# A change to a kernel

A Trainium2 kernel in Tile. Each change is traced through the code before it is run; then its result is given, and at the end why.

## The inputs

From the reference program:

~~~python
D_MODEL = 1024
BATCH = 1
SEQ = 1024
DEPTH = 1
D_MIX = D_MODEL
SSM_WIDTH = D_MIX // 2
SSM_GROUP = 16
SSM_GROUPS = SSM_WIDTH // SSM_GROUP
SSM_STATE = 64
MLA_HEADS = 4
QK_NOPE = 128
QK_ROPE = 64
QK_DIM = QK_NOPE + QK_ROPE
V_HEAD = 128
MLA_WIDTH = MLA_HEADS * V_HEAD
Q_LORA = 256
KV_LORA = 128
PLE_DIM = 256
ROPE_THETA = 10000.0
Q_BLOCK = 128
LN_EPS = 1e-5
RMS_EPS = 1e-6
DT_MIN = 1e-3
DT_MAX = 1e-1
MAX_POS_OFFSET = 4096
DEEPNORM_ALPHA = (2 * DEPTH) ** 0.25
DEEPNORM_BETA = (8 * DEPTH) ** -0.25
IN_SPLITS = (SSM_WIDTH, SSM_WIDTH, Q_LORA, KV_LORA, QK_ROPE, MLA_WIDTH)
D_IN = sum(IN_SPLITS)
IN_SPLIT_POINTS = tuple(int(v) for v in np.cumsum(IN_SPLITS)[:-1])
HEAD_DIM = 64
N_ATTN_HEADS = 8
N_HGRN_HEADS = 8
ATTN_WIDTH = N_ATTN_HEADS * HEAD_DIM
HGRN_WIDTH = N_HGRN_HEADS * HEAD_DIM
MIX_WIDTH = ATTN_WIDTH + HGRN_WIDTH
IN_PROJ_WIDTH = 3 * ATTN_WIDTH + 4 * HGRN_WIDTH
DILATED_CONFIGS = ((128, 1), (512, 4), (2048, 16))
ATTN_BLOCK = 128
N_GROUPS = 4
def setup_inputs(seed=0):
    out = dict(first_inputs(seed))
    for name, value in second_inputs(seed + 1).items():
        if name != "x":
            out[name + "_2"] = value
    return out
def setup_inputs(seed=0):
    import zlib
    import numpy as np
    out = dict(_drawn_inputs(seed))
    spreads = {}
    factors = {'a_re': 64.0,
     'a_im': 29.0,
     'log_dt': 35.136,
     'b_re': 38.728,
     'b_im': 39.672,
     'c_re': 37.576,
     'c_im': 44.536,
     'b_glu': 34.328,
     'q_norm_g': 8.0,
     'kv_norm_g': 5.37,
     'hgrn_gamma_2': 3.729,
     'b_group_2': 6.288,
     'b_router_2': 6.043}
    for name, (base, spread) in spreads.items():
        noise = np.random.default_rng([zlib.crc32(name.encode()), seed]).standard_normal(out[name].shape)
        drawn = base * np.exp(spread * noise) if base else spread * noise
        out[name] = __import__('jax').numpy.asarray(drawn.astype(out[name].dtype))
    for name, factor in factors.items():
        out[name] = (out[name] * factor).astype(out[name].dtype)
    return out
~~~

## The kernel

This version passes the check below. Parts that the changes do not touch are left out, as marked.

~~~python
import itertools
import math
from contextlib import ExitStack
import numpy as np
import concourse.bass as bass
import concourse.bacc as bacc
import concourse.tile as tile
from concourse import mybir
FT = mybir.dt.float32
FR = mybir.dt.float32r
I32 = mybir.dt.int32
AF = mybir.ActivationFunctionType
OP = mybir.AluOpType
AX = mybir.AxisListType
PSUM = bass.MemoryType.PSUM
DRAM = bass.MemoryType.DRAM
S = 1024
D = 1024
NT = 8
# ... lines 20 to 26 left out
C2 = float(np.float32(np.round((TWO_PI - C1) * 2 ** 20) / 2 ** 20))
C3 = float(np.float32(TWO_PI - C1 - C2))
PI_LO = 3.1415925
NEG = -1.0e30
WN = 256
# ... lines 32 to 42 left out
def constants():
    c = {}
    p = np.arange(128)
    cst = np.zeros((128, 256), np.float32)
    cst[:, 0:NTAU] = np.array(TAUS, np.float32)
    cst[:, 17] = np.where(p < 64, 1.0, -1.0)
    cst[:, 18] = np.array(INV_FREQ, np.float32)[p % 32]
    cst[:, 19] = np.where((p // 32) % 2 == 0, -1.0, 1.0)
    cst[:, 20] = 1.0
    cst[:, 32:160] = p.astype(np.float32)
    cst[:, 160] = p
    c["cst"] = cst
    sq = np.zeros((3, 128, 128), np.float32)
    sq[0] = np.eye(128)
    sq[1] = np.where(p[None, :] > p[:, None], NEG, 0.0)
    sq[2] = (p[:, None] < p[None, :])
    c["sq"] = sq
    cst[:, 21] = p < 64
# ... lines 61 to 68 stand in the diff
    mult = ((dist <= 128).astype(np.int64) + ((dist % 4 == 0) & (dist <= 512)) + (dist % 16 == 0))
    lnm = np.where((dist >= 0) & (mult > 0), np.log(np.maximum(mult, 1)), 0.0)
    slopes = 2.0 ** -np.arange(1, 9)
    tab = -slopes[:, None, None] * dist + lnm
    c["alibi"] = np.where((dist >= 0) & (mult > 0), tab, NEG).astype(np.float32)
# ... lines 74 to 76 left out
def bcast_rows(ap, n, parts=128):
    return bass.AP(tensor=ap.tensor, offset=ap.offset, ap=[[0, parts], [1, n]])
class Ctx:
    def __init__(self, tc, I, dbg=None):
        self.tc, self.nc, self.I = tc, tc.nc, I
        self.dbg_out = dbg or {}
        self.es = ExitStack()
        P = lambda **k: self.es.enter_context(tc.tile_pool(**k))
        self.con = P(name="con", bufs=1)
        self.small = P(name="small", bufs=3)
        self.dram = P(name="dram", bufs=1, space=DRAM)
        self.esw = ExitStack()
        self.wp = self.esw.enter_context(tc.tile_pool(name="wp", bufs=8))
        self.es_ps = ExitStack()
        nc = self.nc
        self.cst = self.con.tile([128, 256], FT, name="cst")
        nc.sync.dma_start(self.cst, I["cst"])
# ... lines 94 to 96 left out
    def pool(self, es, name, bufs=1):
# ... lines 98 to 102 left out
    def psum(self, **bufs):
        self.es_ps.close()
        self.es_ps = ExitStack()
        self.pp = {n: self.es_ps.enter_context(self.tc.tile_pool(name="ps" + n, bufs=b, space=PSUM, reuse_waits="tile"))
                   for n, b in bufs.items()}
    def psum_tile(self, tag, shape, dt=FT):
        return self.pp[tag].tile(list(shape), dt, name="ps" + tag)
    def ps(self, shape=(128, 512), dt=FT):
        return self.psum_tile("G", shape, dt)
    def sm(self, shape, dt=FT, name="sm"):
        return self.small.tile(list(shape), dt, name=name)
    def evac(self, dst, src):
        self.flip ^= 1
        if self.flip:
            self.nc.scalar.activation(dst, src, AF.Copy)
        else:
            self.nc.vector.tensor_copy(dst, src)
    def split(self, h, l, src, scale=None):
        nc = self.nc
        if scale is None:
            nc.scalar.activation(h, src, AF.Copy)
            nc.vector.tensor_sub(l, src, f32(h))
        else:
            if isinstance(scale, float):
                nc.scalar.activation(h, src, AF.Copy, scale=scale)
            else:
                nc.scalar.activation(h, src, AF.Identity, scale=scale)
            nc.vector.scalar_tensor_tensor(l, src, scale, f32(h), op0=OP.mult, op1=OP.subtract)
    def wload(self, segs, nk, pj):
        nc = self.nc
        out = []
        n = sum(s.shape[1] for s in segs)
        for kp in range(nk // 2):
            raw = self.wp.tile([128, 2, WN], FT, name="wraw", bufs=2)
            o = 0
            for s in segs:
                w = s.shape[1]
                v = (s.rearrange("(p j) n -> p j n", j=nk) if pj
                     else s.rearrange("(j p) n -> p j n", p=128))
                nc.sync.dma_start(raw[:, :, o:o + w], v[:, 2 * kp:2 * kp + 2, :])
# ... lines 143 to 145 left out
            self.split(h[:, :, :n], l[:, :, :n], raw[:, :, :n])
            out += [(h[:, 0, :n], l[:, 0, :n]), (h[:, 1, :n], l[:, 1, :n])]
        return out
    def mm3(self, ps, a, b, first, last):
# ... lines 150 to 153 left out
        mm(ps, al, bh, start=False, stop=last)
# ... lines 155 to 158 left out
    def rsqrt(self, dst, v):
        nc = self.nc
        n = v.shape[1]
# ... lines 162 to 164 left out
        nc.vector.tensor_scalar(y, t, -1.0, float(0x5F3759DF), op0=OP.mult, op1=OP.add)
        hv = self.sm([128, n], FT, name="rs_h")
        nc.vector.tensor_scalar(hv, v, -0.5, None, op0=OP.mult)
        cur = y.bitcast(FT)
        for i in range(3):
            a = self.sm([128, n], FT, name="rs_a")
            nc.vector.tensor_mul(a, cur, cur)
            b = self.sm([128, n], FT, name="rs_b")
            nc.vector.tensor_mul(b, a, hv)
            o = dst if i == 2 else self.sm([128, n], FT, name="rs_o")
            nc.vector.scalar_tensor_tensor(o, b, 1.5, cur, op0=OP.add, op1=OP.mult)
            cur = o
    def transpose8(self, x, pj, dst, scale=None):
        for q in range(2):
            ps = self.psum_tile("T", [128, 4, 128])
            for i in range(4):
                j = 4 * q + i
                src = x[:, j::8] if pj else x[:, j * 128:(j + 1) * 128]
                self.nc.tensor.transpose(ps[:, i, :], src, self.ident)
            h, l = dst(q)
            if scale is None:
                self.split(h, l, ps)
            else:
                for i in range(4):
                    self.split(h[:, i], l[:, i], ps[:, i], scale=scale(4 * q + i))
    def sincos(self, pool, ang, n, sin_t, cos_t, name, extra=None, r=None):
        nc = self.nc
        k = pool.tile([128, n], FT, name=name + "k", bufs=1)
        src = ang
        if extra is not None:
            nc.vector.tensor_add(k, ang, extra)
            src = k
        nc.vector.tensor_scalar(k, src, 1.0 / TWO_PI, MAGIC, op0=OP.mult, op1=OP.add)
# ... lines 198 to 208 left out
        if cos_t is not None:
            nc.scalar.activation(k, r, AF.Sin, scale=0.5)
# ... lines 211 to 213 left out
    def exp(self, pool, dst, x):
        nc = self.nc
        n = x.shape[1]
# ... lines 217 to 223 left out
        nc.scalar.activation(r, r, AF.Tanh, scale=0.5)
# ... lines 225 to 230 left out
        nc.vector.tensor_mul(dst, r, ki.bitcast(FT))
def block1(c):
    tc, nc, I = c.tc, c.nc, c.I
    d = c.dram
    d_xln = c.d_xln = d.tile([S, D], FT, name="d_xln")
# ... lines 236 to 238 left out
    c.psum(G=4, T=4)
# ... lines 240 to 244 left out
    xp = c.pool(es1, "xT")
# ... lines 246 to 252 left out
    with ExitStack() as es:
        pp = c.pool(es, "p0")
        X = [pp.tile([128, D], FT, name=f"x{m}") for m in range(NT)]
# ... lines 256 to 261 left out
        for m0 in range(0, NT, 2):
            for m, (mb, r) in zip((m0, m0 + 1), ln_stats(c, X[m0:m0 + 2])):
                ms = slice(m * 128, (m + 1) * 128)
# ... lines 265 to 278 left out
    def silu2(dst, ps, n):
        th = stage.tile([128, 512], FT, name="th", bufs=1)
# ... lines 281 to 299 left out
    gate = lambda o, ps: silu2(o, ps, 512)
# ... lines 301 to 312 left out
def ln_stats(c, X):
# ... lines 314 to 316 left out
    for i, x in enumerate(X):
        st = c.sm([128, 2, 6], name="bst")
# ... lines 319 to 328 left out
def glu(c, p):
    nc, I = c.nc, c.I
    d_ys = c.d_ys = c.dram.tile([512, S], FT, name="d_ys")
    yh = p.tile([128, 4, S], FR, name="yh")
    yl = p.tile([128, 4, S], FR, name="yl")
# ... lines 334 to 343 left out
    for mb in range(4):
        for h in range(2):
# ... lines 346 to 352 left out
            th = p.tile([128, 512], FT, name="th", bufs=2)
# ... lines 354 to 360 left out
def mla(c, ym, ess):
    tc, nc, I = c.tc, c.nc, c.I
# ... lines 363 to 431 left out
        c.psum(G=3, T=3, P=2)
# ... lines 433 to 446 left out
    def project(h):
        u = I["w_uq"][:, h * 192:(h + 1) * 192]
        wq = c.wload([u, u[:, 128:192]], 2, False)
        raw = c.wp.tile([128, 2, WN], FT, name="wraw", bufs=2)
# ... lines 451 to 487 left out
    def attention(h):
# ... lines 489 to 520 left out
        for qb in range(NT + 1):
            cur = None
            if qb < NT:
                cur = scores(qb)
# ... lines 525 to 532 left out
                    y = p.tile([128, 512], FT, name="yo", bufs=2)
# ... lines 534 to 536 left out
    for _ in project(0):
        pass
    c.psum(G=1, SC=2, T=2, PO=1)
# ... lines 540 to 545 left out
def out_ple(c, ym, esy):
    tc, nc, I = c.tc, c.nc, c.I
    d_x1 = c.d_x1 = c.dram.tile([S, D], FT, name="d_x1")
    c.psum(G=4, T=4)
# ... lines 550 to 599 left out
    for m2 in range(4):
# ... lines 601 to 607 left out
        ms = slice(m2 * 256, m2 * 256 + 256)
        c.split(pTh[:, :, ms], pTl[:, :, ms], ps.rearrange("p k i n -> p k (i n)"))
    c.hT = []
    def step(m, n, w):
        ms = slice(m * 128, (m + 1) * 128)
# ... lines 613 to 617 left out
        th = q.tile([128, 256], FT, name="th", bufs=2)
        nc.scalar.activation(th, psa, AF.Tanh, scale=0.5)
        nc.vector.scalar_tensor_tensor(th, th, 1.0, psb, op0=OP.add, op1=OP.mult)
# ... lines 621 to 626 left out
    for m in range(NT):
        step(m, 2, w[0])
        step(m, 3, w[1])
        if m % 2:
            c.hT.append(alloc_aT())
            final = ln_stats(c, u[m - 1:m + 1])
            for mm, (mb, r) in zip((m - 1, m), final):
                x = u[mm]
                ms = slice(mm * 128, (mm + 1) * 128)
# ... lines 636 to 643 left out
def rms_transposed(c, q, X, dst, g):
    nc = c.nc
    ss = c.sm([128, 2], name="rss")
    for i, x in enumerate(X):
        junk = q.tile([128, D], FT, name="junk")
        nc.scalar.activation(junk, x, AF.Square, accum_out=ss[:, i:i + 1])
# ... lines 650 to 656 left out
def s5_prep(c, es):
    nc, I = c.nc, c.I
# ... lines 659 to 669 left out
    with ExitStack() as es2:
# ... lines 671 to 684 left out
        for isb, dsts in ((True, (B1, B2)), (False, (t["CA"], t["CB"]))):
# ... lines 686 to 691 left out
            for o, dst in enumerate(dsts):
                ps = c.psum_tile("T", [128, GC, GR])
                for ch in range(GC):
                    src = tl[:, o:o + 2, :, ch] if isb else tl[:, ch, o:o + 2, :]
# ... lines 696 to 745 left out
        for dst, a, b, op in ((t["KB"], B1, B2, OP.subtract), (t["KS"], B2, B1, OP.add)):
# ... lines 747 to 756 left out
        for b in range(8):
# ... lines 758 to 763 left out
            st = p.tile([128, 4, 128], FT, name="st", bufs=1)
# ... lines 765 to 770 left out
def s5_groups(c, es, xs):
    nc, I, t = c.nc, c.I, c.s5
# ... lines 773 to 787 left out
        eng.tensor_tensor(dst, dst, tmp, op=op)
    for b in range(8):
# ... lines 790 to 806 left out
        for i, xp in enumerate((X1p, X2p)):
# ... lines 808 to 817 left out
        R = wp.tile([GC, 4, 8, GC], FT, name="R", bufs=1)
# ... lines 819 to 864 left out
        nc.scalar.activation(v2, v, AF.Square, scale=math.sqrt(0.044715))
        nc.vector.scalar_tensor_tensor(f4(v2), f4(v2), 1.0, f4(v), op0=OP.add, op1=OP.mult)
        nc.scalar.activation(v2, v2, AF.Tanh, scale=math.sqrt(2.0 / math.pi))
# ... lines 868 to 870 left out
def weave(*streams, first=False):
    st = [[g, t, 0.0] for g, t in streams]
    lead = st[0]
    while st and not (first and lead not in st):
# ... lines 875 to 890 left out
def block2(c):
    tc, nc, I = c.tc, c.nc, c.I
# ... lines 893 to 895 left out
    c.psum(G=3, T=2, SC=1, PO=1)
# ... lines 897 to 905 left out
    th = c.sm([128, 4], name="lbt")
    nc.vector.tensor_sub(th, lb[:, 0], lb[:, 1])
    nc.scalar.activation(th, th, AF.Tanh, scale=0.5)
# ... lines 909 to 913 left out
    tok = lambda kk, m: tuple(a[:, kk, (m % 2) * 128:(m % 2) * 128 + 128] for a in c.hT[m // 2])
# ... lines 915 to 917 left out
    QK, V, G, FQ = {}, {}, {}, {}
# ... lines 919 to 931 left out
        nc.scalar.activation(t, ps, AF.Tanh, scale=0.5)
        nc.vector.scalar_tensor_tensor(dst, t, 1.0, ps, op0=OP.add, op1=OP.mult)
# ... lines 934 to 979 left out
        for _ in seq(*gens):
# ... lines 981 to 1029 left out
def dilated(c, p, b, qk, v, d_oa):
    nc = c.nc
    QS, KH, KL = qk
    T = []
    for j in range(2):
        T.append(p.tile([128, S], FT, name="alibi", bufs=2))
        nc.sync.dma_start(T[j], c.I["alibi"][2 * b + j])
    def scores(qb, j):
# ... lines 1038 to 1046 left out
        nc.vector.tensor_tensor_reduce(out=e[:, :L], in0=sc[:, :L], in1=T[j][:, S - L:], scale=1.0,
                                       scalar=NEG, op0=OP.add, op1=OP.max, accum_out=mx)
# ... lines 1049 to 1051 left out
        nc.scalar.activation(e[:, :L], e[:, :L], AF.Exp, bias=nm, scale=1.0, accum_out=l)
# ... lines 1053 to 1078 left out
    for qb in range(NT):
        ed = []
        for j in range(2):
            ed.append(scores(qb, j))
# ... lines 1083 to 1100 left out
def hgrn_front(c, p, b, half, tf, q2):
# ... lines 1102 to 1113 left out
    last = P[:, 31::32]
    c32 = lambda a: a.rearrange("p (c t) -> p c t", t=32)
    nc.vector.tensor_tensor(c32(f), c32(key), last[:, :, None].to_broadcast([128, 16, 32]), op=OP.mult)
    return key, P, R, qi, f, last
def hgrn_pair(c, p, b, vi, FQ, g2, d_yh, ready):
# ... lines 1119 to 1124 left out
    for half in range(2):
        hs = slice(half * 512, half * 512 + 512)
        ahead(b, half)
        key, P, R, qi, ke, last = ready[b, half]
# ... lines 1129 to 1135 left out
        nc.scalar.activation(c.dec[:, :, 1:], last[:, None, 1:].to_broadcast([128, 64, 15]), AF.Copy)
        yield 0.9
        pa = [c.psum_tile("T", [128, 4, 128]) for j in range(2)]
        for m in range(4):
            ms = slice(m * 128, m * 128 + 128)
            for j in range(2):
                a = slice(64 * j, 64 * j + 64)
                nc.tensor.matmul(pa[j][:, m, :], key[a, ms], qi[a, ms], start=True, stop=True)
# ... lines 1144 to 1154 left out
        nc.scalar.activation(Sc.rearrange("p v c -> p c v"), pd, AF.Copy)
        if prev is not None:
            nc.vector.scalar_tensor_tensor(Sc[:, :, 0], prev[:, :, 15], last[:, 0:1], Sc[:, :, 0], op0=OP.mult, op1=OP.add)
# ... lines 1158 to 1162 left out
        for m in range(4):
# ... lines 1164 to 1168 left out
            for cc in cs:
                st = prev[:, :, 15] if cc == 0 else Sc[:, :, cc - 1]
                for j in range(2):
                    a = slice(64 * j, 64 * j + 64)
                    nc.tensor.matmul(po[a, cc * 32:cc * 32 + 32], st[a], qi[a, cc * 32:cc * 32 + 32],
# ... lines 1174 to 1176 left out
        nc.scalar.activation(oh, po, AF.Copy)
        c.dbg("hgrn2x", oh, lambda o: o[b * 128:(b + 1) * 128, hs])
        nc.scalar.activation(sq, po, AF.Square)
        yield 2.5
        pss = c.psum_tile("T", [128, 4, 2])
        for m in range(4):
            nc.tensor.matmul(pss[:, m, :], sq[:, m * 128:m * 128 + 128], c.cst[:, 21:23], start=True, stop=True)
# ... lines 1184 to 1198 left out
            c.split(c.y3[0][:, hs], c.y3[1][:, hs], oh)
        yield 0.9
def finish2(c, last, esb, esm0, m0, mixed, d_yh):
    tc, nc, I = c.tc, c.nc, c.I
    d_h2 = c.d_h2 = c.dram.tile([S, D], FT, name="d_h2")
# ... lines 1204 to 1210 stand in the diff
    W = I["w_out_2"]
    ns = [slice(n * 256, n * 256 + 256) for n in range(4)]
    w = [c.wload([W[0:512, s]], 4, False) for s in ns]
    y3 = c.y3 = [c.xp.tile([128, S], FR, name="y3" + q) for q in "hl"]
    stage = itertools.cycle(y3)
    mix = m0, mixed(mp, range(2, 8), lambda n: f32(next(stage))[:, :n])
    for m in range(NT):
        nc.sync.dma_start(x2[m], c.d_x1[m * 128:(m + 1) * 128, :])
    def attn_part():
        for tiles, parts in mix:
            for n in range(4):
                for i, m in enumerate(tiles):
                    ms = slice(i * 128, i * 128 + 128)
                    ps = c.ps((128, 256))
                    c.gemm(ps, [(tuple(a[:, kk, ms] for a in parts), w[n][kk]) for kk in range(4)])
                    nc.vector.scalar_tensor_tensor(x2[m][:, ns[n]], ps, c.arr[:, m:m + 1], x2[m][:, ns[n]],
# ... lines 1227 to 1229 left out
    last = seq(last[0], last[1]())
    weave((last, 30.0), (rest, 41.6), first=True)
# ... lines 1232 to 1235 left out
    yh, yl = (p.tile([128, 3, S], FR, name=n) for n in ("myh", "myl"))
    for j in range(3):
        for hs in (slice(0, 512), slice(512, 1024)):
            f = p.tile([128, 512], FT, name="yhf", bufs=2)
            nc.sync.dma_start(f, d_yh[j * 128:(j + 1) * 128, hs])
            c.split(yh[:, j, hs], yl[:, j, hs], f)
    wh = [c.wload([W[512:1024, s]], 4, False) for s in ns]
    for _ in rest:
# ... lines 1244 to 1247 left out
    c.rp = c.pool(c.es_x2, "rt")
    c.rawA = c.pool(c.es_x2, "rawA", 8)
    q = c.pool(esf, "f2")
    tc.swap_default_side()
    c.psum(G=3, T=2, PO=1, RK=1, LI=1)
    g2 = q.tile([128, D], FT, name="g2b")
    nc.sync.dma_start(g2, bcast_rows(I["norm2_g_2"], D))
# ... lines 1255 to 1261 left out
    nc.sync.dma_start(br[:, 0:4], bcast_rows(I["b_group_2"], 4))
    nc.sync.dma_start(br[:, 4:36], bcast_rows(I["b_router_2"], 32))
    rt = Route(c, q)
    for m in range(NT):
        ms = slice(m * 128, m * 128 + 128)
        part = lambda kk: (yh[:, kk, ms], yl[:, kk, ms]) if kk < 3 else (y3[0][:, ms], y3[1][:, ms])
        for n in range(4):
            ps = c.ps((128, 256))
            c.gemm(ps, [(part(kk), wh[n][kk]) for kk in range(4)])
            nc.vector.tensor_add(x2[m][:, ns[n]], x2[m][:, ns[n]], ps)
            junk = q.tile([128, 256], FT, name="junk")
            nc.scalar.activation(junk, x2[m][:, ns[n]], AF.Square, accum_out=rt.ss[m][:, n:n + 1])
# ... lines 1274 to 1278 left out
def router(c, p, m, g2, wr, br, rt):
    nc = c.nc
    ms = slice(m * 128, (m + 1) * 128)
    x = c.x2[m]
    c.dbg("x2", x, lambda o: o[ms, :])
    hT = p.tile([128, 8, 128], FT, name="h2T", bufs=2)
    ss = rt.ss[m]
    v = c.sm([128, 1], name="rv")
    nc.vector.tensor_reduce(v, ss, axis=AX.X, op=OP.add)
    nc.vector.tensor_scalar(v, v, 1.0 / D, 1e-6, op0=OP.mult, op1=OP.add)
    r = c.sm([128, 1], name="rr")
    c.rsqrt(r, v)
    for q in range(2):
# ... lines 1292 to 1295 left out
        nc.scalar.activation(hT[:, 4 * q:4 * q + 4], ps, AF.Copy)
# ... lines 1297 to 1300 left out
    rt.step(p, m)
    h = p.tile([128, D], FT, name="h2", bufs=2)
    if m < NT - 1:
        nc.scalar.activation(h, x, AF.Identity, scale=r)
        nc.gpsimd.tensor_tensor(h, h, g2, op=OP.mult)
# ... lines 1306 to 1311 stand in the diff
    def __init__(self, c, k):
        nc = c.nc
        self.c = c
        t = lambda n, dt=FT, name=None: k.tile([128, NT] + n, dt, name=name)
        self.LG = t([36], name="LG")
        self.ss = [k.tile([128, 4], FT, name=f"ss{m}") for m in range(NT)]
        self.OH = [c.rp.tile([128, NT, 32], FR, name=f"OH{i}") for i in range(2)]
        self.OS = t([32], FR, name="OS")
        self.CS = t([32], FR, name="CS")
        self.rank = [c.rp.tile([128, NT], FT, name=f"rk{i}") for i in range(2)]
        self.cnt = c.rp.tile([128, 32], FT, name="cnt")
# ... lines 1323 to 1331 left out
        nc.vector.tensor_scalar(self.rev, c.cst[:, 32:64], -1.0, 64.0, op0=OP.mult, op1=OP.add)
        self.lists = c.psum_tile("LI", [128, 64])
    def first_max(self, p, x, m, dst, dt=FT):
        nc = self.c.nc
        n = x.shape[1]
        nc.vector.tensor_reduce(m, x, axis=AX.X, op=OP.max)
# ... lines 1338 to 1340 left out
        nc.vector.tensor_reduce(mt, t, axis=AX.X, op=OP.max)
        nc.vector.tensor_scalar(dst, t, mt, None, op0=OP.is_equal)
    def step(self, p, m):
# ... lines 1344 to 1371 left out
        tok1 = c.cst[:, 168 + m:169 + m]
        for k in range(2):
            pk = t([32], "pk")
            nc.vector.tensor_tensor_reduce(out=pk, in0=oh[k], in1=ps, scale=1.0, scalar=0.0, op0=OP.mult,
                                           op1=OP.add, accum_out=self.rank[k][:, m:m + 1])
            v = p.tile([128, 64], FR, name="rtV", bufs=4)
            nc.scalar.activation(v[:, 0:32], oh[k], AF.Copy, scale=c.cst[:, 176 + 8 * k + m:177 + 8 * k + m])
            nc.scalar.activation(v[:, 32:64], oh[k], AF.Copy, scale=tok1)
            slot_product(c, p, self.lists, self.rank[k][:, m:m + 1], v, m == 0 and k == 0, m == NT - 1 and k == 1)
    def finish(self, p):
        c, nc = self.c, self.c.nc
        c.idx = c.rp.tile([128, 64], I32, name="idx")
        slot_numbers(c, p, self.lists, c.idx)
# ... lines 1385 to 1391 stand in the diff
        nc.scalar.activation(t4, t4, AF.Exp)
        wg = t([], "wg")
        nc.vector.tensor_reduce(wg, t4, axis=AX.X, op=OP.add)
        nc.vector.reciprocal(wg, wg)
        ed = t([], "ed")
        nc.vector.tensor_sub(ed, self.m12[:, 1], self.m12[:, 0])
        nc.scalar.activation(ed, ed, AF.Exp)
        den = t([], "den")
        nc.vector.tensor_scalar(den, ed, 1.0, None, op0=OP.add)
# ... lines 1401 to 1406 stand in the diff
        tmp = p.tile([128, D], FT, name="yo")
        used = 0
        def t(*n):
            nonlocal used
            w = math.prod(n)
            used += w
            a = tmp[:, used - w:used]
            return a.rearrange("p (a b) -> p a b", b=n[1]) if len(n) > 1 else a
# ... lines 1415 to 1426 left out
        nc.vector.tensor_reduce(ef[:, 0:16], ge, axis=AX.X, op=OP.add)
        nc.vector.tensor_scalar(ef[:, 0:16], ef[:, 0:16], 31.0, None, op0=OP.min)
        nc.vector.tensor_copy(ef[:, 16:17], end[:, 31:32])
        c.meta = c.rp.tile([1, 17], I32, name="meta")
        nc.vector.tensor_copy(c.meta, ef[0:1, :])
        b1 = lambda a, n: a[:, :, None].to_broadcast([128, NT, n])
# ... lines 1433 to 1439 stand in the diff
            nc.vector.tensor_scalar(bq, self.rank[k], 1.0 / 128, -0.49609375, op0=OP.mult, op1=OP.add)
            nc.vector.tensor_scalar(bq, bq, MAGIC, MAGIC, op0=OP.add, op1=OP.subtract)
            nc.vector.scalar_tensor_tensor(sl, bq, -128.0, self.rank[k], op0=OP.mult, op1=OP.add)
            nc.vector.tensor_tensor(st, f32(self.OH[k]), start[:, None, :].to_broadcast([128, NT, 32]), op=OP.mult)
            nc.vector.tensor_reduce(it, st, axis=AX.X, op=OP.add)
            nc.vector.tensor_tensor(it, it, bq, op=OP.add)
            nc.vector.tensor_scalar(z, bq, 0.0, -100.0, op0=OP.is_equal, op1=OP.mult)
            nc.vector.tensor_tensor(it, it, z, op=OP.add)
# ... lines 1448 to 1455 stand in the diff
                nc.vector.tensor_scalar(R[:, m], iota, sl[:, m:m + 1], None, op0=OP.is_equal)
            yield
            ps = c.psum_tile("T", [128, 32])
            for m in range(NT):
                nc.tensor.matmul(ps, R[:, m], v[:, m], start=m == 0, stop=m == NT - 1)
            if k == 0:
                nc.scalar.activation(acc, ps, AF.Copy)
            else:
                nc.vector.tensor_add(acc, acc, ps)
        c.lst = c.rp.tile([128, 32], I32, name="lst")
        slot_numbers(c, None, acc, c.lst, t(32))
def slot_product(c, p, ps, slot, v, first, last):
    R = p.tile([128, 128], FR, name="Rk", bufs=3)
    c.nc.vector.tensor_scalar(R, c.cst[:, 32:160], slot, None, op0=OP.is_equal)
    c.nc.tensor.matmul(ps, R, v, start=first, stop=last)
def slot_numbers(c, p, ps, out, z=None):
    nc = c.nc
    n = out.shape[1]
    z = p.tile([128, n], FT, name="lz") if z is None else z
    nc.vector.tensor_scalar(z, ps, 0.0, 1.0e6, op0=OP.is_equal, op1=OP.mult)
    nc.vector.tensor_tensor(z, z, ps, op=OP.add)
# ... lines 1477 to 1483 stand in the diff
    XG = [c.xp.tile([128, D], FT, name="xg" + q, tag="y3" + q) for q in "hl"]
# ... lines 1485 to 1516 stand in the diff
        if e:
            down(e - 1, prev)
        if e >= 1:
# ... lines 1520 to 1557 stand in the diff
    with tc.For_i(0, n, 1) as i:
        e = nc.values_load(meta[0:1, bass.ds(i, 1)], min_val=0, max_val=31, engines=[mybir.EngineType.SP])
        nc.vector.tensor_copy(cur[:, 0:1], lst[:, bass.ds(i, 1)])
        nc.vector.tensor_copy(cur[:, 1:2], lst[:, bass.ds(i + 16, 1)])
        wts = []
        for nm in ("w_gate_2", "w_up_2", "w_down_2"):
            v = I[nm][bass.ds(e, 1)].rearrange("o (p j) n -> p (o j) n", p=128)
            q = v.shape[1] // 2
            for h in range(2):
# ... lines 1567 to 1576 stand in the diff
    l = p.tile([128, 2, 512], FR, name="el", bufs=4)
    nc.scalar.activation(h, src, AF.Copy)
    (nc.gpsimd if n % 6 == 5 else nc.vector).tensor_tensor(l, src, f32(h), op=OP.subtract)
    return h, l
def expert_up(c, p, xg, wts):
    nc = c.nc
    xh = p.tile([128, 8, 128], FR, name="xh")
    xl = p.tile([128, 8, 128], FR, name="xl")
    for q in range(2):
        ps = c.psum_tile("T", [128, 4, 128])
        for i in range(4):
            nc.tensor.transpose(ps[:, i, :], xg[:, 4 * q + i::8], c.ident)
        c.split(xh[:, 4 * q:4 * q + 4], xl[:, 4 * q:4 * q + 4], ps)
    gu = c.psum_tile("GU", [128, 2, 512])
    for n in range(2):
        for kp in range(4):
            h, l = part_split(c, p, wts[2 * n + kp // 2][:, 2 * (kp % 2):2 * (kp % 2) + 2], 4 * n + kp)
            for i in range(2):
                k = 2 * kp + i
                c.mm3(gu[:, n], (xh[:, k], xl[:, k]), (h[:, i], l[:, i]), k == 0, k == 7)
    th = p.tile([128, 512], FT, name="eth")
    nc.scalar.activation(th, gu[:, 0], AF.Tanh, scale=0.5)
# ... lines 1599 to 1605 stand in the diff
        nc.tensor.transpose(ps[:, j, :], th[:, j::4], c.ident)
    hh = p.tile([128, 4, 128], FR, name="hh", bufs=1)
    hl = p.tile([128, 4, 128], FR, name="hl", bufs=1)
    c.split(hh, hl, ps, scale=0.5)
    py = c.psum_tile("Y", [128, 2, 512])
    for k in range(4):
        h, l = part_split(c, p, wts[k // 2][:, 2 * (k % 2):2 * (k % 2) + 2], 0 if last else 8 + k)
# ... lines 1613 to 1621 stand in the diff
    rt = block2(c)
    c.es_ps.close()
    c.esw.close()
    moe(c, rt, out)
    c.es_ps.close()
    c.es_x2.close()
    c.es.close()
WHOLE = ("ln_emb_g", "ln_emb_b", "hgrn_gamma_2", "norm_f_g_2")
NAMES = ("x", "p", "positions", "ln_emb_g", "ln_emb_b", "w_in", "a_re", "a_im", "log_dt", "b_re", "b_im", "c_re", "c_im",
         "d_skip", "w_glu", "b_glu", "q_norm_g", "w_uq", "kv_norm_g", "w_ukv", "w_out", "w_pg", "w_pp", "ln_g", "ln_b",
         "norm1_g_2", "w_in_2", "attn_norm_g_2", "hgrn_gamma_2", "hgrn_norm_g_2", "w_out_2", "norm2_g_2",
         "w_group_2", "b_group_2", "w_router_2", "b_router_2", "w_gate_2", "w_up_2", "w_down_2", "norm_f_g_2")
def layout(inputs):
    arrays = {}
    for name in NAMES:
        a = np.asarray(inputs[name])
        if name in ("x", "p"):
            a = a.reshape(S, -1)
        elif name == "positions":
            a = a.reshape(-1)
            if a.dtype != np.int32:
                a = a.astype(np.int32)
        elif name not in WHOLE:
            a = a[0]
        arrays[name] = np.ascontiguousarray(a)
    arrays.update(constants())
    return arrays
def kernel(**inputs):
# ... lines 1650 to 1652 left out
    aps = {name: nc.dram_tensor(name, a.shape, mybir.dt.from_np(a.dtype), kind="ExternalInput").ap()
           for name, a in arrays.items()}
    out = nc.dram_tensor("out", (1, S, D), FT, kind="ExternalOutput").ap()
# ... lines 1656 to 1659 left out
~~~

## The check

Each version is built for the chip and then run in the instruction-level simulator with its race detector on. The run must end, and the outputs must be finite and agree with the reference within bounds. A version can fail by a data race, a semaphore race, a deadlock, NaN or inf, wrong values, a read of memory that it has not written, or a refusal by the build. The simulator fills memory that was never written with NaN and refuses most reads of bytes that still belong to an earlier tile. Tile gives a tile its slot at its first write; tiles of one tag take their slots in the order in which the code first writes them, while other ready work may be reordered; a deadlock over slots is found when the kernel is built.

## Change 1, to the kernel above

~~~diff
--- before.py
+++ after.py
@@ -61,8 +61,7 @@
     cst[:, 22] = p >= 64
     tok1 = p[:, None] + 1 + 128 * np.arange(8)[None, :]
     cst[:, 168:176] = tok1
-    cst[:, 176:184] = 2 * tok1 - 1
-    cst[:, 184:192] = 2 * tok1
+    cst[:, 176:192] = 16 * p[:, None] + 1 + np.arange(16)[None, :]
     c["rst"] = (np.arange(512) % 32 == 0).astype(np.float32)
     c["hmask"] = ((p[:, None] // 32 == p[None, :] // 32) & (p[:, None] <= p[None, :])).astype(np.int32)
     dist = p[:, None] - (np.arange(1024)[None, :] - 896)
@@ -1204,7 +1203,8 @@
     c.es_x2 = ExitStack()
     tc.swap_default_side()
     xp = c.xp = c.pool(c.es_x2, "x2")
-    x2 = c.x2 = [xp.tile([128, D], FT, name=f"x2_{m}") for m in range(NT)]
+    x2 = c.x2 = [t[:, i] for t in [xp.tile([128, 2, D], FT, name="x2", bufs=4) for _ in range(4)] for i in range(2)]
+    d_acc = c.d_acc = c.dram.tile([S, D], FT, name="d_acc")
     esm = ExitStack()
     mp = c.pool(esm, "mixa")
     tc.swap_default_side()
@@ -1306,6 +1306,7 @@
     else:
         nc.vector.scalar_tensor_tensor(h, x, r, g2, op0=OP.mult, op1=OP.mult)
     nc.sync.dma_start(c.d_h2[ms, :], h)
+    nc.sync.dma_start(c.d_acc[ms, :], x)
     c.dbg("h2", h, lambda o: o[ms, :])
     c.dbg("lg", rt.LG[:, m, :], lambda o: o[ms, :])
 class Route:
@@ -1385,7 +1386,7 @@
         pc = c.psum_tile("RK", [128, 32])
         nc.tensor.matmul(pc, self.ones, self.CS[:, NT - 1], start=True, stop=True)
         nc.vector.tensor_copy(self.cnt, pc)
-        G = c.G = c.rp.tile([128, 2, NT], FT, name="G")
+        G = c.rp.tile([128, 2, NT], FT, name="G")
         t = lambda n, name: p.tile([128, NT] + n, FT, name="gt_" + name)
         t4 = t([4], "t4")
         nc.vector.tensor_sub(t4, self.LG[:, :, 0:4], self.gmax[:, :, None].to_broadcast([128, NT, 4]))
@@ -1401,6 +1402,8 @@
         nc.vector.reciprocal(den, den)
         nc.vector.tensor_mul(G[:, 0, :], wg, den)
         nc.vector.tensor_mul(G[:, 1, :], G[:, 0, :], ed)
+        d_g = c.d_g = c.dram.tile([2 * S, 1], FT, name="d_g")
+        nc.sync.dma_start(d_g.rearrange("(p f) o -> p (f o)", p=128), G.rearrange("p k m -> p (k m)"))
     def over(self, p):
         c, nc = self.c, self.c.nc
         iota = c.cst[:, 32:160]
@@ -1433,7 +1436,7 @@
         tok1 = c.cst[:, 168:176]
         yield
         acc = t(32)
-        bq, sl, it, z, idc = t(NT), t(NT), t(NT), t(NT), t(NT)
+        bq, sl, it, z = t(NT), t(NT), t(NT), t(NT)
         st = ge.rearrange("p a b -> p (a b)")[:, :256].rearrange("p (a b) -> p a b", b=32)
         oi = ge.rearrange("p a b -> p (a b)")[:, 256:384].rearrange("p (a b) -> p a b", b=16)
         for k in range(2):
@@ -1448,8 +1451,7 @@
             nc.vector.tensor_scalar(it, it, -1.0, None, op0=OP.add)
             nc.vector.tensor_tensor(oi, iota[:, None, :16].to_broadcast([128, NT, 16]), b1(it, 16), op=OP.is_equal)
             v = par[:, 2 * k:2 * k + 2].rearrange("p a (m e) -> p (a m) e", e=32)
-            nc.vector.tensor_scalar(idc, tok1, 2.0, float(k - 1), op0=OP.mult, op1=OP.add)
-            nc.vector.tensor_tensor(v[:, :, 0:16], oi, b1(idc, 16), op=OP.mult)
+            nc.vector.tensor_tensor(v[:, :, 0:16], oi, b1(c.cst[:, 176 + 8 * k:184 + 8 * k], 16), op=OP.mult)
             nc.vector.tensor_tensor(v[:, :, 16:32], oi, b1(tok1, 16), op=OP.mult)
             R = p.tile([128, 8, 128], FR, name="xl")
             for m in range(NT):
@@ -1477,7 +1479,6 @@
     nc.vector.tensor_scalar(out, z, -1.0, None, op0=OP.add)
 def moe(c, rt, out):
     tc, nc, I = c.tc, c.nc, c.I
-    d_y = c.dram.tile([2 * S, D], FT, name="d_y")
     es = ExitStack()
     c.psum(T=2, GU=2, Y=1)
     rawB = c.pool(es, "rawB", 4)
@@ -1485,32 +1486,27 @@
     nc.gpsimd.memset(XG[0], 0.0)
     nc.scalar.activation(XG[1], XG[0], AF.Copy)
     mp = c.pool(es, "mp", 2)
-    raws = [c.rawA] * 8 + [rawB] * 4
+    raws = [c.rawA.tile] * 8 + [lambda s, t, name: c.xp.tile(s, t, name=name, tag="x2", bufs=4)] * 4 + [rawB.tile] * 4
     nraw = 0
-    scat = []
+    gates = [c.rp.tile([128, 1], FT, name=f"gate{i}") for i in range(2)]
+    for g in gates:
+        nc.gpsimd.memset(g, 0.0)
     def load(n, e):
         nonlocal nraw
         w = []
         v = I[n][e].rearrange("(p j) n -> p j n", p=128)
         for h in range(2):
-            w.append(raws[nraw % len(raws)].tile([128, 8 // 2, 512], FT, name="raw"))
+            w.append(raws[nraw % len(raws)]([128, 4, 512], FT, name="raw"))
             nraw += 1
             q = v.shape[1] // 2
             nc.sync.dma_start(w[-1].rearrange("p j n -> p (j n)"), v[:, h * q:h * q + q, :].rearrange("p j n -> p (j n)"))
         return w
-    def gather(e):
-        nc.gpsimd.indirect_dma_start(out=XG[e % 2], out_offset=None, in_=c.d_h2,
-                                     in_offset=bass.IndirectOffsetOnAxis(ap=c.idx[:, 32 + e:33 + e], axis=0),
-                                     bounds_check=S - 1, oob_is_err=False)
     def down(e, hid):
-        st = expert_down(c, mp, hid, load("w_down_2", e), c.idx[:, e:e + 1], d_y, e == 31)
-        for o in scat:
-            tc.declare_no_dep(st.ins, o.ins, reason="rows of other assignments")
-        scat.append(st)
+        expert_down(c, mp, hid, load("w_down_2", e), c.idx[:, 32 + e:33 + e], gates[e % 2], e == 31)
     prev = None
     over = rt.over(mp)
     for e in range(32):
-        gather(e)
+        gather(c, XG[e % 2], gates[e % 2], c.idx[:, 32 + e:33 + e], c.idx[:, e:e + 1])
         hid = expert_up(c, mp, XG[e % 2], load("w_gate_2", e) + load("w_up_2", e))
         if e >= 1:
             next(over, None)
@@ -1520,38 +1516,36 @@
             next(over, None)
         prev = hid
     down(31, prev)
-    overflow(c, mp, XG[0], c.lst, c.meta, d_y, c.rawA)
+    overflow(c, mp, XG[0], gates[0], c.lst, c.meta, c.rawA)
     es.close()
     with ExitStack() as es:
         p = c.pool(es, "fin", 2)
         gf = p.tile([128, D], FT, name="gf", bufs=1)
-        Y = []
+        nc.sync.dma_start(gf, bcast_rows(I["norm_f_g_2"], D))
+        X = []
         for m in range(NT):
-            if m == 2:
-                nc.sync.dma_start(gf, bcast_rows(I["norm_f_g_2"], D))
-            Y.append(p.tile([128, 2, D], FT, name="yl", bufs=NT))
-            nc.sync.dma_start(Y[m], d_y[2 * m * 128:2 * (m + 1) * 128, :].rearrange("(p k) d -> p k d", k=2))
+            X.append(p.tile([128, D], FT, name="x3", bufs=NT))
+            nc.sync.dma_start(X[m], c.d_acc[m * 128:(m + 1) * 128, :])
         for ms in ((0, 1), (2, 3), (4, 5), (6,), (7,)):
             n = len(ms)
             ss = c.sm([128, n], name=f"rss{n}")
             for i, m in enumerate(ms):
-                x, y = c.x2[m], Y[m]
-                for k in range(2):
-                    nc.vector.scalar_tensor_tensor(x, y[:, k], c.G[:, k, m:m + 1], x, op0=OP.mult, op1=OP.add)
-                nc.scalar.activation(y[:, 0], x, AF.Square, accum_out=ss[:, i:i + 1])
+                junk = p.tile([128, D], FT, name="junk")
+                nc.scalar.activation(junk, X[m], AF.Square, accum_out=ss[:, i:i + 1])
             v = c.sm([128, n], name=f"rv{n}")
             nc.vector.tensor_scalar(v, ss, 1.0 / D, 1e-6, op0=OP.mult, op1=OP.add)
             r = c.sm([128, n], name=f"rr{n}")
             c.rsqrt(r, v)
             for i, m in enumerate(ms):
-                x = c.x2[m]
-                if m not in (5, 7):
-                    nc.scalar.activation(x, x, AF.Identity, scale=r[:, i:i + 1])
-                    nc.gpsimd.tensor_tensor(x, x, gf, op=OP.mult)
-                else:
-                    nc.vector.scalar_tensor_tensor(x, x, r[:, i:i + 1], gf, op0=OP.mult, op1=OP.mult)
+                x = X[m]
+                nc.vector.scalar_tensor_tensor(x, x, r[:, i:i + 1], gf, op0=OP.mult, op1=OP.mult)
                 nc.sync.dma_start(out[m * 128:(m + 1) * 128, :], x)
-def overflow(c, p, xg, lst, meta, d_y, raw):
+def gather(c, x, g, tok, ig):
+    for dst, src, idx in ((x, c.d_h2, tok), (g, c.d_g, ig)):
+        c.nc.gpsimd.indirect_dma_start(out=dst, out_offset=None, in_=src,
+                                       in_offset=bass.IndirectOffsetOnAxis(ap=idx, axis=0),
+                                       bounds_check=src.shape[0] - 1, oob_is_err=False)
+def overflow(c, p, xg, gate, lst, meta, raw):
     tc, nc, I = c.tc, c.nc, c.I
     cur = c.con.tile([128, 2], I32, name="cur")
     n = nc.values_load(meta[0:1, 16:17], min_val=0, max_val=15)
@@ -1567,10 +1561,8 @@
                 wts.append(raw.tile([128, 4, 512], FT, name="raw"))
                 nc.sync.dma_start(wts[-1].rearrange("p j n -> p (j n)"),
                                   v[:, h * q:h * q + q, :].rearrange("p j n -> p (j n)"))
-        nc.gpsimd.indirect_dma_start(out=xg, out_offset=None, in_=c.d_h2,
-                                     in_offset=bass.IndirectOffsetOnAxis(ap=cur[:, 1:2], axis=0),
-                                     bounds_check=S - 1, oob_is_err=False)
-        expert_down(c, p, expert_up(c, p, xg, wts[:4]), wts[4:], cur[:, 0:1], d_y)
+        gather(c, xg, gate, cur[:, 1:2], cur[:, 0:1])
+        expert_down(c, p, expert_up(c, p, xg, wts[:4]), wts[4:], cur[:, 1:2], gate)
 def part_split(c, p, src, n):
     nc = c.nc
     h = p.tile([128, 2, 512], FR, name="eh", bufs=4)
@@ -1599,7 +1591,7 @@
     nc.vector.scalar_tensor_tensor(th, th, 1.0, gu[:, 0], op0=OP.add, op1=OP.mult)
     nc.vector.tensor_mul(th, th, gu[:, 1])
     return th
-def expert_down(c, p, th, wts, slots, d_y, last=False):
+def expert_down(c, p, th, wts, tok, gate, last=False):
     nc = c.nc
     ps = c.psum_tile("T", [128, 4, 128])
     for j in range(4):
@@ -1613,9 +1605,9 @@
         for n in range(2):
             c.mm3(py[:, n], (hh[:, k], hl[:, k]), (h[:, n], l[:, n]), k == 0, k == 3)
     yo = p.tile([128, D], FT, name="yo")
-    nc.scalar.activation(yo, py.rearrange("p a n -> p (a n)"), AF.Copy)
-    return nc.gpsimd.indirect_dma_start(out=d_y, out_offset=bass.IndirectOffsetOnAxis(ap=slots, axis=0),
-                                        in_=yo, in_offset=None, bounds_check=2 * S - 1, oob_is_err=False)
+    nc.scalar.activation(yo, py.rearrange("p a n -> p (a n)"), AF.Identity, scale=gate)
+    nc.gpsimd.indirect_dma_start(out=c.d_acc, out_offset=bass.IndirectOffsetOnAxis(ap=tok, axis=0), in_=yo,
+                                 in_offset=None, bounds_check=S - 1, oob_is_err=False, compute_op=OP.add)
 def build(tc, I, out, dbg=None):
     c = Ctx(tc, I, dbg)
     block1(c)
~~~

### Trace

1. The hunks, in order.
- `constants`: cst columns 176:192 become `16*p + 1 + arange(16)`.
- `finish2`: x2 becomes eight halves of four [128,2,D] tiles, tag "x2", bufs=4. DRAM tile d_acc [1024,1024] is new.
- `router`: a DMA stores x into d_acc rows.
- `Route.finish`: G becomes local and is stored to DRAM tile d_g [2048,1].
- `over`: idc goes; cst slices supply the first 16 columns of v.
- `moe`: d_y, scat and declare_no_dep go. raws becomes 8 rawA, 4 "x2" slots and 4 rawB. Two [128,1] gates are added, and a shared `gather` fetches x and gate.
- Final stage: loads X from d_acc; no combination with G; all scaling is on the vector engine.
- `overflow`: gather with gate; token list into expert_down.
- `expert_down`: yo is scaled by gate, then scattered with `compute_op=OP.add` into d_acc.

2. Do the new index constants address d_g correctly? `d_g.rearrange("(p f) o -> p (f o)", p=128)` gives row p*16+f. `G.rearrange("p k m -> p (k m)")` gives f = 8k+m. `step` uses column `176 + 8*k + m`, whose value is 16p+1+8k+m. For p=0,k=0,m=0 that is 1, minus 1 in slot_numbers, row 0. For p=127,k=1,m=7 it is 2032+1+15=2048, row 2047. For p=5,k=1,m=3 it is 92, row 91 = 5*16+11. The smallest value is 1, so the `ps == 0` test for an empty slot still works. The old columns also ran from 1 to 2048, so the integer width going through the FR matmul is unchanged. The shape (128,16) fits.

3. `over`: `b1(c.cst[:, 176 + 8*k:184 + 8*k], 16)` is [128,8] broadcast to [128,8,16], matching oi. k=0 takes 176:184, k=1 takes 184:192, the same rows as step 2. Removing idc only lowers `used` in tmp. Columns of lst: 0..15 gate rows, 16..31 tokens. In `overflow`, cur[:,0:1] comes from lst column i and cur[:,1:2] from i+16; `gather(c, xg, gate, cur[:, 1:2], cur[:, 0:1])` takes tokens then gate rows, as its signature `tok, ig` asks. The main loop passes idx 32+e as tokens and e as gate rows, and step's v holds gates in 0:32 and tokens in 32:64. All consistent.

4. Is x2 the same data? Tile t, half i gives m=2t+i, each [128,1024], so `x2[m][:, ns[n]]` keeps its shape. Bytes: 4 × 8 KiB = 32 KiB, as 8 × 4 KiB before. Pairs now share a tile, which at most adds ordering between halves.

5. Could the reuse of "x2" slots hit live data? nraw 8..11 ask for xp tiles with tag "x2", 4*512*4 = 8 KiB, the slot size. Loads: e=0 uses 0..3, e=1 uses 4..7, down(0) takes 8 and 9 (x2), e=2 takes 10, 11 (x2) and 12, 13 (rawB). Tile 8 needs every access of x2[0], x2[1] done, among them the gemm adds, router reads, h and the new d_acc store. All stand earlier in the program, before `moe`, and the final stage no longer reads c.x2, so the release waits on nothing later. Sixteen tiles on, nraw 24..27 need the first four released by their part_split readers. No cycle appears.

6. Who writes d_acc before the first read? Router stores x for each m while x2[m] is final: `h` goes to a separate tile and nothing printed alters x afterwards. The scatters name d_acc as `out`, so they depend on all eight stores through Tile's tracking.

7. Is accumulation ordered? The DMA page of the Trainium skill warns that an accumulate reads its destination and writes later, so another write in between is lost, and asks for a wait on the earlier DMA's semaphore. The old code lifted these edges by `tc.declare_no_dep(st.ins, o.ins, ...)`; the diff removes exactly that. Scatter e=1 therefore has a WAW edge on scatter e=0, up to 31 on 30, and the loop's scatter on 31. Between loop trips the default back edge drains and barriers. The final loads carry RAW edges on d_acc.

8. Repeated indices in one scatter? The same page says that only one of a repeated row's addends lands. A slot list holds one expert's tokens. The one-hot that fills the lists per k gives a token one expert; the left-out lines of `step` choose the second, and the earlier combination already needed two distinct assignments. Each token appears once per expert, and a token's two experts fall in different DMAs. Empty slots are 999999, above S-1, and are skipped with `oob_is_err=False`.

9. Gate buffer life. `gather` for e=2 rewrites gates[0]; its last reader is down(0)'s activation, issued in trip e=1, so a WAR edge exists. down(1) in trip 2 reads gates[1], filled in trip 1. down(31) reads gates[1], and overflow uses gates[0], last read by down(30). Unfilled rows: the memset 0.0 gives finite values, later old gates; those rows are dropped by the scatter. XG was memset as before.

10. d_g before its read: G[:,0] and G[:,1] are written in finish, then stored; c.idx, which moe already uses, is made in the same function. The gather's `bounds_check=src.shape[0] - 1` is 2047 for d_g and 1023 for d_h2.

11. Legality. `AF.Identity, scale=gate` with a [128,1] SBUF operand reads PSUM and writes SBUF; ScalarE takes a per-partition scale. The two-bank py read is as before. Accumulation during DMA belongs to GpSimd's software path by the DMA page, and it is issued there. Memset of gates on gpsimd touches SBUF only.

12. Scaling: hh carries 0.5 and th is doubled, so y is right; yo = g*y and d_acc = x + g0*y0 + g1*y1, the old sum in another order.

13. Slots of "yo": over's tmp, down(0), down(1), ... keep their order. down(1) needs the release of tmp or of down(0)'s yo, and over's remaining work depends on R, par and a "T" tile, not on a scatter, so serialised scatters add no cycle.

14. Final stage: 8×4 KiB X, 2×4 KiB junk and 4 KiB gf make 44 KiB, against 68 KiB before. The gates add a few bytes; the rest of the total cannot be formed.

15. Weighing: the riskiest access is the accumulate into shared d_acc rows by successive scatters; the deletion of the declare_no_dep loop closes it, since Tile's WAW edges stand. Indices, lifetimes and slots agree. The remaining doubt is the builder's acceptance of an accumulating indirect scatter and four-byte rows. The forecast is a pass.

Verdict before the run: it passes the check (chance of passing: 83 in 100).

### Result

The version passed the check.

## Why change 1 passed

A near version produced NaN or inf:

~~~text
NonfiniteError: d_y_16469 has 262144 nan elements, 100%
~~~

From that version to this one (the hunks that bear on the fault; 9 others are left out):

~~~diff
--- before.py
+++ after.py
@@ -1205,5 +1204,6 @@
     tc.swap_default_side()
     xp = c.xp = c.pool(c.es_x2, "x2")
-    x2 = c.x2 = [xp.tile([128, D], FT, name=f"x2_{m}") for m in range(NT)]
+    x2 = c.x2 = [t[:, i] for t in [xp.tile([128, 2, D], FT, name="x2", bufs=4) for _ in range(4)] for i in range(2)]
+    d_acc = c.d_acc = c.dram.tile([S, D], FT, name="d_acc")
     esm = ExitStack()
     mp = c.pool(esm, "mixa")
@@ -1307,4 +1307,5 @@
         nc.vector.scalar_tensor_tensor(h, x, r, g2, op0=OP.mult, op1=OP.mult)
     nc.sync.dma_start(c.d_h2[ms, :], h)
+    nc.sync.dma_start(c.d_acc[ms, :], x)
     c.dbg("h2", h, lambda o: o[ms, :])
     c.dbg("lg", rt.LG[:, m, :], lambda o: o[ms, :])
@@ -1478,5 +1480,4 @@
 def moe(c, rt, out):
     tc, nc, I = c.tc, c.nc, c.I
-    d_y = c.dram.tile([2 * S, D], FT, name="d_y")
     es = ExitStack()
     c.psum(T=2, GU=2, Y=1)
@@ -1494,22 +1497,15 @@
         v = I[n][e].rearrange("(p j) n -> p j n", p=128)
         for h in range(2):
-            w.append(raws[nraw % len(raws)].tile([128, 8 // 2, 512], FT, name="raw"))
+            w.append(raws[nraw % len(raws)]([128, 4, 512], FT, name="raw"))
             nraw += 1
             q = v.shape[1] // 2
             nc.sync.dma_start(w[-1].rearrange("p j n -> p (j n)"), v[:, h * q:h * q + q, :].rearrange("p j n -> p (j n)"))
         return w
-    def gather(e):
-        nc.gpsimd.indirect_dma_start(out=XG[e % 2], out_offset=None, in_=c.d_h2,
-                                     in_offset=bass.IndirectOffsetOnAxis(ap=c.idx[:, 32 + e:33 + e], axis=0),
-                                     bounds_check=S - 1, oob_is_err=False)
     def down(e, hid):
-        st = expert_down(c, mp, hid, load("w_down_2", e), c.idx[:, e:e + 1], d_y, e == 31)
-        for o in scat:
-            tc.declare_no_dep(st.ins, o.ins, reason="rows of other assignments")
-        scat.append(st)
+        expert_down(c, mp, hid, load("w_down_2", e), c.idx[:, 32 + e:33 + e], gates[e % 2], e == 31)
     prev = None
     over = rt.over(mp)
     for e in range(32):
-        gather(e)
+        gather(c, XG[e % 2], gates[e % 2], c.idx[:, 32 + e:33 + e], c.idx[:, e:e + 1])
         hid = expert_up(c, mp, XG[e % 2], load("w_gate_2", e) + load("w_up_2", e))
         if e >= 1:
@@ -1521,23 +1517,20 @@
         prev = hid
     down(31, prev)
-    overflow(c, mp, XG[0], c.lst, c.meta, d_y, c.rawA)
+    overflow(c, mp, XG[0], gates[0], c.lst, c.meta, c.rawA)
     es.close()
     with ExitStack() as es:
         p = c.pool(es, "fin", 2)
         gf = p.tile([128, D], FT, name="gf", bufs=1)
-        Y = []
+        nc.sync.dma_start(gf, bcast_rows(I["norm_f_g_2"], D))
+        X = []
         for m in range(NT):
-            if m == 2:
-                nc.sync.dma_start(gf, bcast_rows(I["norm_f_g_2"], D))
-            Y.append(p.tile([128, 2, D], FT, name="yl", bufs=NT))
-            nc.sync.dma_start(Y[m], d_y[2 * m * 128:2 * (m + 1) * 128, :].rearrange("(p k) d -> p k d", k=2))
+            X.append(p.tile([128, D], FT, name="x3", bufs=NT))
+            nc.sync.dma_start(X[m], c.d_acc[m * 128:(m + 1) * 128, :])
         for ms in ((0, 1), (2, 3), (4, 5), (6,), (7,)):
             n = len(ms)
             ss = c.sm([128, n], name=f"rss{n}")
             for i, m in enumerate(ms):
-                x, y = c.x2[m], Y[m]
-                for k in range(2):
-                    nc.vector.scalar_tensor_tensor(x, y[:, k], c.G[:, k, m:m + 1], x, op0=OP.mult, op1=OP.add)
-                nc.scalar.activation(y[:, 0], x, AF.Square, accum_out=ss[:, i:i + 1])
+                junk = p.tile([128, D], FT, name="junk")
+                nc.scalar.activation(junk, X[m], AF.Square, accum_out=ss[:, i:i + 1])
             v = c.sm([128, n], name=f"rv{n}")
             nc.vector.tensor_scalar(v, ss, 1.0 / D, 1e-6, op0=OP.mult, op1=OP.add)
@@ -1614,7 +1606,7 @@
             c.mm3(py[:, n], (hh[:, k], hl[:, k]), (h[:, n], l[:, n]), k == 0, k == 3)
     yo = p.tile([128, D], FT, name="yo")
-    nc.scalar.activation(yo, py.rearrange("p a n -> p (a n)"), AF.Copy)
-    return nc.gpsimd.indirect_dma_start(out=d_y, out_offset=bass.IndirectOffsetOnAxis(ap=slots, axis=0),
-                                        in_=yo, in_offset=None, bounds_check=2 * S - 1, oob_is_err=False, compute_op=OP.add)
+    nc.scalar.activation(yo, py.rearrange("p a n -> p (a n)"), AF.Identity, scale=gate)
+    nc.gpsimd.indirect_dma_start(out=c.d_acc, out_offset=bass.IndirectOffsetOnAxis(ap=tok, axis=0), in_=yo,
+                                 in_offset=None, bounds_check=S - 1, oob_is_err=False, compute_op=OP.add)
 def build(tc, I, out, dbg=None):
     c = Ctx(tc, I, dbg)
~~~

The riskiest new access is the scatter in `expert_down`. With `compute_op=OP.add` it reads its destination rows before adding to them, so every row needs a value before the first scatter. In the passing version, `nc.sync.dma_start(c.d_acc[ms, :], x)` in `router` supplies it: for m = 0..7 it stores 128 rows of the final residual each time, 1024 rows in all, and the scatter is ordered behind it through Tile's tracking of `c.d_acc`.

The near version has the same `compute_op=OP.add`, but its target is `d_y = c.dram.tile([2 * S, D], FT, name="d_y")`, which no printed line fills first. The simulator's unwritten bytes are NaN, and NaN plus a row stays NaN, hence 100%. The count 262144 is 256 × 1024, the size of one `Y[m]` load from `d_y`, so the message likely names that read.

Successive adds to one token's row stay ordered because the `declare_no_dep` loop went with `scat`. The deciding rule, that an accumulate reads its destination, is the Trainium skill's on DMA; the NaN fill is the simulator's. A chip would add onto whatever the memory held (not run).

The trace in hindsight. The forecast was right. Step 6 decided it: `router` writes all eight d_acc blocks before any scatter adds to them. Step 7 covered the other half, the order of the adds. Step 2's rows 0, 91 and 2047, step 5's tile numbers, step 8's 999999 and step 14's 44 and 68 KiB recount correctly. Step 8's distinct second expert rests on left-out lines of `step`, and step 13's slot order for "yo" on left-out parts of `over`. The pass settles the doubt in step 15 about the builder taking an accumulating indirect scatter and the four-byte gate rows, in the build and the simulator only.

To carry over. When a scatter into DRAM gains an accumulate, find the line that writes every destination row before the first add, and check that no declared independence lets two adds to one row overlap.
